# A change to a kernel

A Trainium2 kernel in raw Bass. Each change is traced through the code before it is run; then its result is given, and at the end why.

## The inputs

From the reference program:

~~~python
D_MODEL = 1024
BATCH = 1
SEQ = 1024
DEPTH = 2
DEC_BATCH = 1
DEC_SEQ = 32
PAST_LEN = 128
CHUNK = 64
N_META = 16
HEAD_DIM = 64
N_HEADS = 8
N_KV_HEADS = 2
N_GROUPS = N_HEADS // N_KV_HEADS
IDX_HEADS = 4
IDX_DIM = 64
ROT_DIM = HEAD_DIM // 4
ROPE_THETA = 500000.0
CONV_DIM = D_MODEL // 2
CONV_WIDTH = 3
D_FF = 4 * D_MODEL
TOPK_MAX = 256
Q_BLOCK = 128
EPS = 1e-6
Q_COLS = N_HEADS * HEAD_DIM
KV_COLS = N_KV_HEADS * HEAD_DIM
END_Q = Q_COLS
END_K = END_Q + KV_COLS
END_V = END_K + KV_COLS
END_IQ = END_V + IDX_HEADS * IDX_DIM
END_IK = END_IQ + IDX_DIM
END_IW = END_IK + IDX_HEADS
END_CB = END_IW + CONV_DIM
END_CC = END_CB + CONV_DIM
END_CX = END_CC + CONV_DIM
END_GA = END_CX + D_MODEL
D_IN = END_GA + D_MODEL
kernel_name = "hybrid_dsa_shortconv_stream_step"
_drawn_inputs = setup_inputs
def setup_inputs(seed: int = 0) -> dict:
    key = jax.random.key(seed)
    ks = jax.random.split(key, 16)
    f32 = jnp.float32
    def nrm(k, shape, scale):
        return jax.random.normal(k, shape, f32) * scale
    return {
        "x_prompt": nrm(ks[0], (BATCH, SEQ, D_MODEL), 1.0),
        "x_sample": nrm(ks[1], (DEC_BATCH, DEC_SEQ, D_MODEL), 1.0),
        "cache_k": nrm(ks[2], (DEPTH, DEC_BATCH, PAST_LEN, N_KV_HEADS, HEAD_DIM), 1.0),
        "cache_v": nrm(ks[3], (DEPTH, DEC_BATCH, PAST_LEN, N_KV_HEADS, HEAD_DIM), 1.0),
        "cache_kidx": nrm(ks[4], (DEPTH, DEC_BATCH, PAST_LEN, IDX_DIM), 1.0),
        "state_conv": nrm(ks[5], (DEPTH, DEC_BATCH, CONV_WIDTH - 1, CONV_DIM), 1.0),
        "meta_tokens": nrm(ks[6], (N_META, D_MODEL), 1.0),
        "norm_gains": 1.0 + nrm(ks[7], (DEPTH, 4, D_MODEL), 0.05),
        "w_in": nrm(ks[8], (DEPTH, D_MODEL, D_IN), D_MODEL ** -0.5),
        "conv_w": nrm(ks[9], (DEPTH, CONV_WIDTH, CONV_DIM), CONV_WIDTH ** -0.5),
        "w_attn_out": nrm(ks[10], (DEPTH, Q_COLS, D_MODEL), Q_COLS ** -0.5),
        "w_conv_out": nrm(ks[11], (DEPTH, CONV_DIM, D_MODEL), CONV_DIM ** -0.5),
        "w_o": nrm(ks[12], (DEPTH, D_MODEL, D_MODEL), D_MODEL ** -0.5),
        "w_up": nrm(ks[13], (DEPTH, D_MODEL, D_FF), D_MODEL ** -0.5),
        "w_down": nrm(ks[14], (DEPTH, D_FF, D_MODEL), D_FF ** -0.5),
    }
def setup_inputs(seed=0):
    import zlib
    import numpy as np
    out = dict(_drawn_inputs(seed))
    spreads = {}
    factors = {}
    for name, (base, spread) in spreads.items():
        noise = np.random.default_rng([zlib.crc32(name.encode()), seed]).standard_normal(out[name].shape)
        drawn = base * np.exp(spread * noise) if base else spread * noise
        out[name] = __import__('jax').numpy.asarray(drawn.astype(out[name].dtype))
    for name, factor in factors.items():
        out[name] = (out[name] * factor).astype(out[name].dtype)
    return out
~~~

## The kernel

This version passes the check below. Parts that the changes do not touch are left out, as marked.

~~~python
import numpy as np
import concourse.bass as bass
from concourse import mybir
from contextlib import ExitStack
F32, F32R, U32, BF16 = mybir.dt.float32, mybir.dt.float32r, mybir.dt.uint32, mybir.dt.bfloat16
I32 = mybir.dt.int32
ALU, ACT, AX = mybir.AluOpType, mybir.ActivationFunctionType, mybir.AxisListType
P = 128
D_MODEL, SEQ, DEPTH, DEC_SEQ, PAST = 1024, 1024, 2, 32, 128
CHUNK, N_META, HD, NH, NKV, NIDX, ROT = 64, 16, 64, 8, 2, 4, 16
CONV, D_FF, TOPK_P, TOPK_S, EPS = 512, 4096, 256, 40, 1e-6
GROUP = NH // NKV
KT = D_MODEL // P
META0, NEW0 = SEQ, SEQ + N_META
NTOK = SEQ + N_META + DEC_SEQ
T, NCH = 1074, 3
CW = T // NCH
PAST0, NKEY = NTOK, NTOK + PAST
SPECIAL = SEQ // P
MS = N_META + DEC_SEQ
ORDER = [SPECIAL] + list(range(SPECIAL))
ROWS = [P] * SPECIAL + [MS]
C_IK, C_K, C_V, C_IW = 768, 832, 960, 1088
QC, QG = 1092, 364
# ... lines 25 to 33 left out
EXT = [N_META + P * (i + 1) for i in range(SPECIAL)] + [MS + PAST]
RANKED = [SPECIAL] + list(range(1, SPECIAL))
SC_OFF, MB_OFF = {}, {}
_o = 0
for _t in RANKED:
    SC_OFF[_t] = _o
    _o += EXT[_t]
SC_COLS = _o
_o = 0
for _t in ORDER:
    MB_OFF[_t] = _o
    _o += EXT[_t]
MB_COLS = _o
BIG = 1e30
BITS = 31
def pieces(t):
    if t == SPECIAL:
        return [(0, META0, EXT[t])]
    out, c = [(0, META0, N_META)], N_META
    while c < EXT[t]:
        n = min(512 - c % 512, EXT[t] - c)
# ... lines 55 to 57 left out
def key_tiles(t):
    if t == SPECIAL:
        return [(0, META0, MS, SPECIAL), (MS, PAST0, PAST, SPECIAL + 1)]
    return [(N_META + P * j, P * j, P, j) for j in range(t + 1)] + [(0, META0, N_META, SPECIAL)]
def row_pieces(t):
    return pieces(t) if EXT[t] <= 1024 else [(0, 0, 512), (512, 512, 512)]
NGRP = 9 * NKV
ROW_UNITS = [(i, g) for i in range(NGRP) for g in range(0 if EXT[ORDER[i // NKV]] <= 1024 else -1, GROUP)]
ROW_NO = {u: k for k, u in enumerate(ROW_UNITS)}
NROW = len(ROW_UNITS)
LONG = max(EXT)
CONST_COLS = {"gain": DEPTH * 4 * KT, "convw": DEPTH * 3 * 4, "state": DEPTH * 4 * 2,
              "rcos": 9 * ROT, "rsin": 9 * ROT, "negk": 8, "posk": 8, "adm": EXT[SPECIAL], "ident": P}
def build(nc, d):
    ctx = ExitStack()
    with ctx:
        names = set()
        def sem(name):
            assert name not in names
            names.add(name)
            return ctx.enter_context(nc.semaphore(name))
# ... lines 79 to 84 left out
        def region(nbytes):
            o = top[0]
            top[0] = (o + nbytes + 31) // 32 * 32
            assert top[0] <= nc.sbuf_usable_end, top[0]
            return o
        def at(name, shape, dt, offset):
            return nc.alloc_sbuf_tensor_at(name, shape, dt, offset=offset)
# ... lines 92 to 94 left out
        r_x = region(KT * T * 4 + 160)
        r_a = region(2 * KT * QC * 4)
        r_h = region(2 * KT * T * 4)
        r_q = region(10 * 256 * 4 + 2 * NKEY * 4)
        r_w = region(4 * 1024 * 4)
        X = at("X", [P, KT, T], F32, r_x)
        SC = at("SC", [P, SC_COLS], F32, r_x)
        MB = at("MB", [P, MB_COLS], BF16, r_x + SC_COLS * 4)
        SB = at("SB", [P, QC], F32, r_x + SC_COLS * 4 + MB_COLS * 2 + 32)
        assert SC_COLS * 4 + MB_COLS * 2 + 32 + QC * 4 <= KT * T * 4 + 160
        GA = at("GA", [P, 2, T], F32, r_x)
        GB = at("GB", [P, 2, T], F32, r_x + 2 * ROW)
        MA = at("MA", [P, T], F32, r_x + 4 * ROW)
        MBB = at("MBB", [P, T], F32, r_x + 5 * ROW)
        MM = at("MM", [P, 2, T], F32, r_x + 6 * ROW)
        WQ = at("WQ", [P, 2, KT, QC], F32R, r_a)
        A = at("A", [P, 2, KT, T], F32R, r_a)
        CU = at("CU", [P, 1080], F32, r_a)
        CY = at("CY", [P, T], F32, r_a + 1080 * 4)
        CB = at("CB", [P, T], F32, r_a + 1080 * 4 + ROW)
        CC = at("CC", [P, T], F32, r_a + KT * T * 4)
        GS = at("GS", [P, 2, T], F32, r_a + KT * T * 4 + ROW)
        H = at("H", [P, 2, KT, T], F32R, r_h)
        HN = at("HN", [P, KT, T], F32, r_h + KT * T * 4)
        KS = at("KS", [P, 4, NKEY], F32R, r_h)
        r_k = r_h + 16 * NKEY
        QS = at("QS", [P, 3, NH, P], F32R, r_k)
        PA = at("PA", [P, 2 * GROUP, LONG], F32, r_k + 12288)
        PB = at("PB", [P, GROUP, LONG], F32, r_x)
        O2 = at("O2", [P, 2, 2, P], F32, r_k + 12288 + 2 * GROUP * LONG * 4)
# ... lines 125 to 131 stand in the diff
        RS = at("RS", [P, T], F32, r_q + 3 * ROW)
        W = at("W", [P, 2, 2, KT, P], F32R, r_w)
        ST = at("ST", [P, NBLK, P], F32R, r_w)
        R0 = at("R0", [P, EXT[7]], F32, r_w + NBLK * P * 4)
        KH = at("KH", [P, 4, P], F32R, r_w + NBLK * P * 4 + 4160)
        assert NBLK * P * 4 + 4160 + 2048 <= 16384 and EXT[7] * 4 <= 4160
        r_m = r_x + SC_COLS * 4
        R1 = at("R1", [P, EXT[7]], F32, r_m)
        QH = at("QH", [P, NH, P], F32R, r_m + 4160)
        PR = at("PR", [P, 3, PAST], F32, r_m + 4160 + 4096)
# ... lines 142 to 148 stand in the diff
        RAW = own("RAW", [P, 2, QC], F32)
        IQ = own("IQ", [P, 4, P], F32R)
        RT = own("RT", [P, 2, NROT, ROT], F32)
        WI = own("WI", [P, 2, NIDX], F32)
        CST = own("CST", [P, sum(CONST_COLS.values())], F32)
        cst, _c = {}, 0
        for k, n in CONST_COLS.items():
            cst[k] = CST[:, _c:_c + n]
            _c += n
        SQRT = own("SQRT", [P, 1], F32)
        identr = own("identr", [P, P], F32R)
        ones = own("ones", [P, P], F32)
        MEAN = own("MEAN", [P, 3, 9], F32)
# ... lines 162 to 166 left out
        LEAST = own("LEAST", [P, 3 * GROUP], F32)
        TAIL = own("TAIL", [P, GROUP], F32)
        DEN = own("DEN", [P, 3 * GROUP], F32)
        RDEN = own("RDEN", [P, 3 * GROUP], F32)
        CO = own("CO", [P, 4, 4], F32)
        PS = ctx.enter_context(nc.psum_tensor("PS", [P, 8, 512], F32))
        def bank(b, n=3):
            return PS[:, b:b + n, 0:CW]
        def ch(ap):
            return ap.rearrange("p (c n) -> p c n", c=NCH)
        flat = PS[:, :, :].rearrange("p b n -> p (b n)")
# ... lines 178 to 184 left out
        slab_done = sem("slab_done")
        x_stored = sem("x_stored")
        xt_in = [sem("xt_in0"), sem("xt_in1")]
        sq_made, sq_added = sem("sq_made"), sem("sq_added")
        sums_done, std_done, rs_done, rs_bcast, rs_copied, norm_used = (
            sem("sums_done"), sem("std_done"), sem("rs_done"), sem("rs_bcast"), sem("rs_copied"),
            sem("norm_used"))
        h_hi, h_lo = sem("h_hi"), sem("h_lo")
        h2_lo = sem("h2_lo")
        x_new = sem("x_new")
        past_in, past_hi, past_lo = sem("past_in"), sem("past_hi"), sem("past_lo")
        past_stored = sem("past_stored")
        proj_done, sb_copied, roped, st_hi, st_lo = (
# ... lines 198 to 204 stand in the diff
        topk_step = sem("topk_step")
        gates_drained, gates_stored = sem("gates_drained"), [sem("gates_stored0"), sem("gates_stored1")]
# ... lines 207 to 213 stand in the diff
        o_made, o_hi, o_lo = sem("o_made"), sem("o_hi"), sem("o_lo")
        pads_zero, mask0 = sem("pads_zero"), sem("mask0")
        rs_step = sem("rs_step")
        gate_in = [sem("gate_in0"), sem("gate_in1")]
        half_done = sem("half_done")
        half_drained, merge_step, merge_drained, m_hi, m_lo = (
            sem("half_drained"), sem("merge_step"), sem("merge_drained"), sem("m_hi"), sem("m_lo"))
        wo_drained = sem("wo_drained")
        up_scaled = sem("up_scaled")
        up_drained, up_sq, a_hi, a_lo = sem("up_drained"), sem("up_sq"), sem("a_hi"), sem("a_lo")
        acc_zero, down_drained = sem("acc_zero"), sem("down_drained")
        y_out = sem("y_out")
        N_TOPK = 8 + 11 + 11 * BITS + 1 + 8 * 7 + 1
        STEPS = [(a, kv, kt) for a in range(9) for kv in range(NKV) for kt in range(len(key_tiles(ORDER[a])))]
        NU = len(STEPS)
        ENDS = [u + 1 for u, (_, _, kt) in enumerate(STEPS) if u + 1 == NU or STEPS[u + 1][2] == 0]
        block = ctx.enter_context(nc.Block())
        @block.sync
        def _(sp):
            sp.dma_start(CST[:, :], d["consts"]).then_inc(inputs_in, 16)
            for l in range(DEPTH):
                for k in range(KT):
                    sp.wait_ge(raw_split, l * NRAW + k + 1)
                    sp.dma_start(RAW[:, k % 2, :], d["w_qkv"][bass.ds(l * KT + k, 1), :, :]
                                 .rearrange("a p c -> p (a c)")).then_inc(raw_in[k % 2], 16)
                with sp.Fori(0, NSLAB // 2) as g:
                    for s in range(2):
                        sp.wait_ge(raw_split, l * NRAW + KT + g * 2 + s + 1)
                        sp.dma_start(RAW[:, s, 0:KT * P],
                                     d["w_slab"][bass.ds(l * NSLAB + g * 2 + s, 1), :, :]
# ... lines 244 to 254 left out
        def _(g_):
# ... lines 256 to 301 left out
        def _(pe):
# ... lines 303 to 307 left out
            def slab_step(s, b0, act, k, first, last):
                for w, a in ((0, 0), (0, 1), (1, 0)):
                    for c in range(NCH):
                        mm = nc.tensor.matmul(PS[:, b0 + c, 0:CW], W[:, s, w, k, :],
# ... lines 312 to 324 left out
            def sums(n):
                pe.wait_ge(sq_added, (n + 1) * KT)
                for t in range(9):
                    m = ROWS[t] if t < 8 else T - SEQ
                    last = nc.tensor.matmul(PS[0:m, 6, t:t + 1], SS[:, t * P:t * P + m], ones[:, 0:1],
                                            start=True, stop=True)
                last.then_inc(sums_done, 1)
            def broadcast(n, b0=0):
                for t in range(9):
                    pe.wait_ge(rs_done, n * 9 + t + 1)
                    m = ROWS[t] if t < 8 else T - SEQ
# ... lines 336 to 344 left out
            for l in range(DEPTH):
                norm(l * 4)
                pe.wait_ge(rs_copied, (l * 4 + 1) * 2)
                def proj(n, ks=range(KT)):
                    if n >= 9:
                        return
                    t = ORDER[n]
                    m = ROWS[t]
                    if n and 0 in ks:
                        pe.wait_ge(sb_copied, l * 9 + n)
                    for k in ks:
# ... lines 356 to 359 left out
                        for a, w in ((0, 0), (0, 1), (1, 0)):
                            for b in range(3):
                                last = nc.tensor.matmul(PS[0:m, b, 0:QG], H[:, a, k, t * P:t * P + m],
# ... lines 363 to 367 left out
                def turn(n, blocks, b0, evacs):
                    m = ROWS[ORDER[n]]
                    if evacs:
                        pe.wait_ge(turned_out, l * 36 + evacs)
                    for i, blk in enumerate(blocks):
# ... lines 373 to 376 left out
                def scores(n, h):
                    t = ORDER[n]
                    m = ROWS[t]
                    if t not in RANKED:
                        return
                    j = RANKED.index(t)
# ... lines 383 to 425 left out
                            pe.wait_ge(idx_relu, (l + 1) * 32)
                        else:
                            jj, ww = divmod(i - 2, 3)
                            if ww == 0:
                                pe.wait_ge(cc_drained, l * 4 + jj + 1)
                            else:
                                pe.wait_ge(conv_drained, l * 8 + 2 * jj + ww)
                        slab(l, i, i % 2, 3 * (i % 2), H)
                with pe.Fori(0, NGATE // 2) as g:
                    for s in range(2):
                        slab_in(l, S_GATE + g * 2 + s)
                        pe.wait_ge(conv_drained, l * 8 + 7 + s)
                        pe.wait_ge(gates_drained, l * NGATE + g * 2 + s + 1)
# ... lines 439 to 455 stand in the diff
                        if q < 0:
                            pe.wait_ge(tail_masked, (l * NKV + before % NKV + 1) * GROUP)
                        else:
                            pe.wait_ge(masked, (l * NGRP + before) * GROUP + q + 1)
                    c0 = 1024 * (k % 2)
                    if g < 0:
                        units = [(q, N_META * q, META0, N_META) for q in range(GROUP)]
                    else:
                        units = [(g, dst, key, w) for dst, key, w in row_pieces(t)]
                    for q, dst, key, w in units:
                        for x in range(2):
                            last = nc.tensor.matmul(flat[0:m, c0 + dst:c0 + dst + w],
                                                    QS[:, a % 3, GROUP * kv + q, 0:m],
                                                    KS[:, 2 * kv + x, key:key + w],
                                                    start=(x == 0), stop=(x == 1))
                    last.then_inc(logit_done, 1)
                def turn_p(u):
                    a, kv, kt = STEPS[u]
                    t, i = ORDER[a], NKV * a + kv
                    m = ROWS[t]
                    dst, _, w, _ = key_tiles(t)[kt]
                    if u >= 2:
                        pe.wait_ge(pt_made, l * NU + u - 1)
                    for g in range(GROUP):
                        if kt == 0:
                            pe.wait_ge(p_ready, (l * NGRP + i) * GROUP + g + 1)
                        last = nc.tensor.transpose(PS[0:w, 4 + u % 2, g * m:(g + 1) * m],
                                                   prob(i, g)[0:m, dst:dst + w], cst["ident"][0:m, 0:m])
                    last.then_inc(turned_p, 1)
                def values(u):
                    a, kv, kt = STEPS[u]
                    t = ORDER[a]
                    m = ROWS[t]
                    _, _, w, vt = key_tiles(t)[kt]
# ... lines 490 to 496 stand in the diff
                for i, g in ROW_UNITS:
                    if i < 2:
                        logits(i, g)
                turn_p(0)
                for u, (a, kv, kt) in enumerate(STEPS):
                    i, n = NKV * a + kv, len(key_tiles(ORDER[a]))
                    for j, g in ROW_UNITS:
                        if j == i + 2 and min(max(g, 0), n - 1) == kt:
                            logits(j, g)
                    if u + 1 < NU:
                        turn_p(u + 1)
                    values(u)
                with pe.Fori(0, NMERGE // 2) as g:
                    for s in range(2):
                        pe.wait_ge(conv_lo, (l + 1) * 4)
                        pe.wait_ge(masked, (l + 1) * NGRP * GROUP)
# ... lines 513 to 580 left out
        def _(act):
            def copy(out, in_):
                return nc.scalar.activation(out, in_, ACT.Copy)
# ... lines 584 to 587 left out
            def std(n, b0=0):
                nc.scalar.activation(SQRT[:, :], cst["ident"][:, 0:1], ACT.Sqrt).then_inc(act_self, 1)
                act.wait_ge(sums_done, n + 1)
                nc.scalar.activation(MEAN[:, 0, 0:8], PS[:, 6, 0:8], ACT.Copy,
                                     scale=1.0 / D_MODEL, bias=EPS).then_inc(act_self, 1)
                nc.scalar.activation(MEAN[0:T - SEQ, 0, 8:9], PS[0:T - SEQ, 6, 8:9], ACT.Copy,
# ... lines 594 to 597 left out
                copy(RS[:, 0:SEQ], flat[:, b0 * 512:b0 * 512 + SEQ]).then_inc(rs_copied, 1)
                o = CW if b0 else SEQ
                copy(RS[:, SEQ:T], flat[:, o:o + T - SEQ]).then_inc(rs_copied, 1)
            def split_h(l):
                for j in range(KT):
                    act.wait_ge(norm_used, l * 3 * KT + j + 1)
                    copy(H[:, 0, j, :], HN[:, j, :]).then_inc(h_hi, 1)
# ... lines 605 to 614 left out
            act.wait_ge(inputs_in, 16)
            copy(identr[:], cst["ident"][:]).then_inc(consts_ready, 1)
            for s_ in (gates_drained, wo_drained, up_drained):
                act.sem_inc(s_, 2)
            for s_ in (gates_stored[0], gates_stored[1], conv_out):
                act.sem_inc(s_, 16)
            act.sem_inc(x_new, KT)
            for l in range(DEPTH):
                for j in range(KT):
                    act.wait_ge(x_in[j // 2], 16)
                    act.wait_ge(x_new, l * 2 * KT + j + 1)
                    square(l * 4, j)
                for j in range(KT):
# ... lines 628 to 634 stand in the diff
                act.dma_start(PR[:, :, :], d["past_k"][bass.ds(l, 1)].rearrange("a p x n -> p (a x) n"))\
                   .then_inc(past_in, 16)
                act.wait_ge(past_in, (l + 1) * 32)
                copy(IK[:, 0, PAST0:NKEY], PR[:, 0, :]).then_inc(past_hi, 1)
                copy(KH[:, 0:4:2, :], PR[:, 1:3, :]).then_inc(past_hi, 1)
                def relu_scores(n, h):
                    m, t = ROWS[ORDER[n]], ORDER[n]
                    if t not in RANKED:
                        return
                    j = RANKED.index(t)
                    act.wait_ge(idx_done, l * 32 + 4 * j + h + 1)
                    if 4 * j + h >= 2:
                        act.wait_ge(idx_added, l * 32 + 4 * j + h - 1)
                    dst = (R0, R1)[h % 2]
                    nc.scalar.activation(dst[0:m, 0:EXT[t]], flat[0:m, 2560:2560 + EXT[t]], ACT.Relu)\
                        .then_inc(idx_relu, 1)
                def copy_out(n):
                    if n >= 9:
                        return
                    m, nn = ROWS[ORDER[n]], l * 9 + n
                    act.wait_ge(proj_done, nn + 1)
                    if n:
                        act.wait_ge(st_lo, nn * 3)
                        act.wait_ge(wi_copied, nn)
                        act.wait_ge(cache_out, nn * 16)
                        act.wait_ge(v_put, nn)
                    copy(SB[0:m, :].rearrange("p (b c) -> p b c", b=3), PS[0:m, 0:3, 0:QG])\
                        .then_inc(sb_copied, 1)
                def put_v(n):
                    if n >= 9:
# ... lines 665 to 671 stand in the diff
                        return
                    t, m, nn = ORDER[n], ROWS[ORDER[n]], l * 9 + n
                    act.wait_ge(roped, nn + 1)
                    act.dma_start(d["kvi"][bass.ds(l, 1), t * P:t * P + m, :].rearrange("a m c -> (a m) c"),
                                  SB[0:m, C_IK:C_IW]).then_inc(cache_out, 16)
                    if n:
                        act.wait_ge(turned, l * 27 + 3 * n)
                    copy(ST[0:m, 0:12, 0:HD],
                         SB[0:m, 0:C_IK].rearrange("p (h c) -> p h c", c=HD)).then_inc(st_hi, 1)
                    for half in range(2):
                        copy(ST[0:m, 12:18:2, half * HD:(half + 1) * HD],
                             SB[0:m, C_IK:C_V].rearrange("p (h c) -> p h c", c=HD)).then_inc(st_hi, 1)
                copy_out(0)
                act.wait_ge(past_lo, (l + 1) * 2)
                act.dma_start(d["ks_keep"][:, :, PAST0:NKEY], KH[:, :, :].bitcast(F32)).then_inc(past_stored, 16)
                put_v(0)
                stage(0)
                for n, t in enumerate(ORDER):
                    m, nn = ROWS[t], l * 9 + n
# ... lines 691 to 697 left out
                    copy(IQ[:, :, 0:m], PS[:, 3, :].rearrange("p (h n) -> p h n", h=4)[:, :, 0:m])\
                        .then_inc(turned_out, 1)
                    copy(IK[:, :, t * P:t * P + m],
                         PS[:, 4, 0:2 * P].rearrange("p (h n) -> p h n", h=2)[:, :, 0:m])\
# ... lines 702 to 704 left out
                    copy(QH[:, :, 0:m], flat[:, 1536:2560].rearrange("p (h n) -> p h n", h=NH)[:, :, 0:m])\
# ... lines 706 to 712 left out
                    copy(KH[:, :, 0:m], PS[:, 3, :].rearrange("p (h n) -> p h n", h=4)[:, :, 0:m])\
# ... lines 714 to 719 left out
                def conv_hi_copy(j):
                    act.wait_ge(conv_drained, l * 8 + 2 * j + 2)
                    copy(A[:, 0, 4 + j, :], CB[:, :]).then_inc(conv_hi, 1)
                for j in range(4):
# ... lines 724 to 726 left out
                    copy(ch(CC[:, :]), bank(3 * (3 * j % 2))).then_inc(cc_drained, 1)
# ... lines 728 to 731 left out
                act.dma_start(d["conv_o"][bass.ds(l, 1)].rearrange("a p j c -> p (a j) c"), CO[:, :, :])\
                   .then_inc(conv_out, 16)
                with act.Fori(0, NGATE // 2) as g:
                    for s in range(2):
                        act.wait_ge(slab_done, l * NSLAB + S_GATE + g * 2 + s + 1)
                        act.wait_ge(gates_stored[s], (l * 8 + g + 1) * 16)
                        nc.scalar.activation(ch(GS[:, s, :]), bank(3 * s), ACT.Sigmoid)\
                            .then_inc(gates_drained, 1)
                        act.wait_ge(gates_drained, l * NGATE + g * 2 + s + 3)
                        act.dma_start(d["gates"][bass.ds(g * 2 + s, 1), :, :]
                                      .rearrange("a p c -> p (a c)"), GS[:, s, :])\
                            .then_inc(gates_stored[s], 16)
                act.wait_ge(slab_done, l * NSLAB + S_MERGE)
                act.wait_ge(ks_stored, (l + 1) * 9 * 16)
                act.wait_ge(qs_stored, (l + 1) * 9 * 16)
                def q_load(a):
# ... lines 748 to 757 stand in the diff
                    act.wait_ge(o_made, (l * 18 + i + 1) * 2)
                    copy(A[:, 0, 2 * kv:2 * kv + 2, t * P:t * P + m], O2[:, i % 2, :, 0:m]).then_inc(o_hi, 1)
                def exponent(i, g):
                    t, c = ORDER[i // NKV], i % 3 * GROUP + g
                    m, row = ROWS[t], prob(i, g)[0:ROWS[t], 0:EXT[t]]
                    act.wait_ge(masked, (l * NGRP + i) * GROUP + g + 1)
                    nc.scalar.activation(row, row, ACT.Exp, bias=LEAST[0:m, c:c + 1], scale=-1.0,
                                         accum_out=DEN[0:m, c:c + 1]).then_inc(exp_done, 1)
                for g in range(GROUP):
                    exponent(0, g)
                i = 0
                for u, (a, kv, kt) in enumerate(STEPS):
                    t, now = ORDER[a], NKV * a + kv
                    m, w, n = ROWS[t], key_tiles(t)[kt][2], len(key_tiles(t))
                    if kv == 0 and kt == 0 and 0 < a < 7:
                        q_load(a + 2)
# ... lines 774 to 776 left out
                    copy(PT[0:w, u % 3, 0:GROUP * m], PS[0:w, 4 + u % 2, 0:GROUP * m]).then_inc(pt_made, 1)
                    for g in range(GROUP):
# ... lines 779 to 786 left out
                def gate_load(i, s):
                    for buf, i0 in ((GA, 0), (GB, 8)):
                        act.dma_start(buf[:, s, :], d["gates"][bass.ds(i0 + i, 1), :, :]
                                      .rearrange("a p c -> p (a c)")).then_inc(gate_in[s], 16)
                def merge_tile(g, s, more):
                    n = l * NMERGE + g * 2 + s
                    act.wait_ge(merge_step, n + 1)
                    copy(H[:, 0, bass.ds(g * 2 + s, 1), :].rearrange("p a n -> p (a n)"), MM[:, s, :])\
# ... lines 795 to 806 left out
                for s in range(2):
                    n = l * NMERGE + NMERGE - 2 + s
                    act.wait_ge(merge_step, n + 1)
                    copy(H[:, 0, NMERGE - 2 + s, :], MM[:, s, :]).then_inc(m_hi, 1)
                with act.Fori(0, NWO // 2) as g:
                    for s in range(2):
# ... lines 813 to 815 left out
                        copy(X[:, bass.ds(g * 2 + s, 1), :].rearrange("p a (c n) -> p (a c) n", c=NCH),
# ... lines 817 to 819 left out
                for j in range(KT):
                    act.wait_ge(x_new, (l * 2 + 1) * KT + j + 1)
                    nc.scalar.activation(H[:, 0, j, :], X[:, j, :], ACT.Copy,
                                         scale=cst["gain"][:, bass.ds(l * 32 + 16 + j, 1)]).then_inc(h_hi, 1)
# ... lines 824 to 826 left out
                with act.Fori(0, NFB) as b:
                    with act.Fori(0, 4) as g:
                        for s in range(2):
# ... lines 830 to 835 left out
                            copy(A[:, 0, bass.ds(g * 2 + s, 1), :].rearrange("p a n -> p (a n)"),
# ... lines 837 to 846 left out
        def _(dve):
# ... lines 848 to 858 left out
            def inv_rms(n):
# ... lines 860 to 869 left out
                for t in range(9):
                    m = ROWS[t] if t < 8 else T - SEQ
                    V_.tensor_scalar(DN[0:m, t, 0:m], cst["ident"][0:m, 0:m], MEAN[0:m, 2, t:t + 1], 2.0,
                                     ALU.mult, ALU.mult).then_inc(rs_done, 1)
            def scale_row(l, w, j):
                V_.scalar_tensor_tensor(X[:, j, :] if w % 2 else HN[:, j, :], X[:, j, :], cst["gain"][:, bass.ds(l * 32 + w * 8 + j, 1)],
# ... lines 876 to 886 left out
            def lo_row(l, j):
                dve.wait_ge(x_new, (l * 2 + 1) * KT + j + 1)
                dve.wait_ge(h_hi, (l * 2 + 1) * KT + j + 1)
                V_.scalar_tensor_tensor(H[:, 1, j, :], X[:, j, :], cst["gain"][:, bass.ds(l * 32 + 16 + j, 1)],
# ... lines 891 to 898 left out
                    V_.tensor_tensor(X[:, j, :], X[:, j, :], XT[:, j, :], ALU.add).then_inc(x_new, 1)
                    if w == 0 and j:
                        lo_row(l, j - 1)
                if w == 0:
                    lo_row(l, KT - 1)
            V_.memset(MEAN[:, :, :], 1.0)
            V_.memset(CNT[:], 0.0).then_inc(consts_ready, 1)
            for s_ in (a_lo, down_drained):
                dve.sem_inc(s_, 2)
            for s_ in (merge_drained, half_drained):
                dve.sem_inc(s_, 1)
            dve.wait_ge(inputs_in, 16)
            for l in range(DEPTH):
# ... lines 912 to 918 stand in the diff
                                 ALU.subtract).then_inc(past_lo, 1)
                V_.tensor_tensor(KH[:, 1:4:2, :], PR[:, 1:3, :], KH[:, 0:4:2, :].bitcast(F32),
                                 ALU.subtract).then_inc(past_lo, 1)
                def rotate(n):
                    if n >= 9:
                        return
                    t, m, nn = ORDER[n], ROWS[ORDER[n]], l * 9 + n
                    heads = SB[0:m, 0:NROT * HD].rearrange("p (h c) -> p h c", c=HD)
                    cos = cst["rcos"][0:m, t * ROT:(t + 1) * ROT].unsqueeze(1).broadcast_to([m, NROT, ROT])
                    sin = cst["rsin"][0:m, t * ROT:(t + 1) * ROT].unsqueeze(1).broadcast_to([m, NROT, ROT])
                    hr = ROT // 2
                    dve.wait_ge(sb_copied, nn + 1)
                    V_.tensor_tensor(RT[0:m, 0, :, :], heads[:, :, 0:ROT], cos, ALU.mult).then_inc(rope_step, 1)
                    V_.tensor_tensor(RT[0:m, 1, :, 0:hr], heads[:, :, hr:ROT], sin[:, :, 0:hr],
# ... lines 933 to 937 left out
                    V_.tensor_copy(WI[0:m, n % 2, :], SB[0:m, C_IW:QC]).then_inc(wi_copied, 1)
# ... lines 939 to 941 left out
                def lo_parts(n):
                    if n >= 9:
                        return
                    m, nn = ROWS[ORDER[n]], l * 9 + n
                    dve.wait_ge(roped, nn + 1)
                    dve.wait_ge(st_hi, (nn + 1) * 3)
                    V_.tensor_tensor(ST[0:m, 0:12, HD:P], SB[0:m, 0:C_IK].rearrange("p (h c) -> p h c", c=HD),
                                     ST[0:m, 0:12, 0:HD].bitcast(F32), ALU.subtract).then_inc(st_lo, 1)
                    for half in range(2):
                        V_.tensor_tensor(ST[0:m, 13:18:2, half * HD:(half + 1) * HD],
                                         SB[0:m, C_IK:C_V].rearrange("p (h c) -> p h c", c=HD),
                                         ST[0:m, 12:18:2, 0:HD].bitcast(F32), ALU.subtract).then_inc(st_lo, 1)
                def add_scores(n, h):
                    t, m = ORDER[n], ROWS[ORDER[n]]
                    if t not in RANKED:
                        return
                    j = RANKED.index(t)
                    row = SC[0:m, SC_OFF[t]:SC_OFF[t] + EXT[t]]
# ... lines 960 to 962 left out
                    src = (R0, R1)[h % 2][0:m, 0:EXT[t]]
# ... lines 964 to 980 left out
                def by_segment(pick, b0):
                    for c, nb, lo, hi, col in segs:
                        n = nb * (hi - lo)
                        o, x = (ap.rearrange("p (c n) -> p c n", c=nb) for ap in pick(c * CW + lo, col, n))
                        last = V_.tensor_tensor(o, PS[:, b0 + c:b0 + c + nb, lo:hi], x, ALU.mult)
                    return last
                def conv_input(j):
                    st = cst["state"][:, bass.ds(l * 8 + j * 2, 2)]
                    cw = [cst["convw"][:, bass.ds(l * 12 + w * 4 + j, 1)] for w in range(3)]
# ... lines 990 to 1019 left out
                k_ = [0]
                def did(ins):
                    ins.then_inc(topk_step, 1)
                    k_[0] += 1
                def settled():
                    dve.wait_ge(topk_step, l * N_TOPK + k_[0])
                def row(t):
                    return SC[0:ROWS[t], SC_OFF[t]:SC_OFF[t] + EXT[t]]
                dve.wait_ge(idx_added, (l + 1) * 32)
                did(V_.tensor_tensor(row(SPECIAL), row(SPECIAL), cst["adm"][0:MS, :], ALU.add))
                for t in RANKED[1:]:
                    did(V_.memset(SC[0:CHUNK, SC_OFF[t] + EXT[t] - CHUNK:SC_OFF[t] + EXT[t]], -BIG))
                settled()
                def count(c, t, at_least, op):
                    m = ROWS[t]
                    did(V_.tensor_scalar(PASS[0:m, SC_OFF[t]:SC_OFF[t] + EXT[t]], row(t), at_least, cst["negk"][0:m, c:c + 1],
                                         op, ALU.add, accum_out=CNT[0:m, c:c + 1]))
                for c, t in enumerate(RANKED):
# ... lines 1038 to 1046 left out
                for b in range(BITS - 1, -1, -1):
                    did(V_.scalar_tensor_tensor(TC[:], TU[:], 1 << b, TX[:], ALU.bitwise_or, ALU.bitwise_xor))
                    settled()
                    for c, t in enumerate(RANKED):
                        count(c, t, TC[0:ROWS[t], c:c + 1].bitcast(F32), ALU.is_ge)
                    settled()
                    did(V_.tensor_scalar(TC[:], CNT[:], 0.0, float(1 << b), ALU.is_ge, ALU.mult))
                    settled()
                    did(V_.tensor_tensor(TU[:], TU[:], TC[:], ALU.bitwise_or))
                    j, step = divmod(BITS - 1 - b - 1, 3)
                    if b < BITS - 1 and step == 0 and 1 <= j <= 4:
                        conv_lo_part(j - 1)
                    if b < BITS - 1 and step < 2 and j < 4:
                        (conv_input, conv_gate)[step](j)
                    settled()
                did(V_.tensor_tensor(TC[:], TU[:], TX[:], ALU.bitwise_xor))
                settled()
                dve.wait_ge(cache_out, (l + 1) * 9 * 16)
                dve.wait_ge(qs_stored, (l + 1) * 9 * 16)
# ... lines 1066 to 1079 stand in the diff
                                                  ALU.add, ALU.max))
                        settled()
                        did(V_.tensor_tensor_scan(rank[:, 0:MS], eq[:, 0:MS], eq[:, 0:MS], rank[:, e - 1:e],
                                                  ALU.add, ALU.max))
# ... lines 1084 to 1096 stand in the diff
                def mask_row(i, g):
                    a = i // NKV
                    t, k = ORDER[a], ROW_NO[i, g]
                    m, c0, c = ROWS[t], 1024 * (k % 2), i % 3 * GROUP + g
                    dve.wait_ge(logit_done, l * NROW + k + 1)
                    if i >= 3:
                        dve.wait_ge(turned_p, l * NU + ENDS[i - 3])
                    if g < 0:
                        for q in range(GROUP):
                            last = V_.tensor_tensor_reduce(
                                prob(i, q)[0:m, 0:N_META], flat[0:m, c0 + N_META * q:c0 + N_META * (q + 1)],
                                MB[0:m, MB_OFF[t]:MB_OFF[t] + N_META], -HD ** -0.5, 3e38, ALU.add, ALU.min,
                                TAIL[0:m, q:q + 1])
                            last.then_inc(tail_masked, 1)
                        return
                    first, w = row_pieces(t)[0][1], sum(w for _, _, w in row_pieces(t))
                    lo, start = EXT[t] - w, 3e38
                    if lo:
                        dve.wait_ge(tail_masked, (l * NKV + i % NKV) * GROUP + g + 1)
                        start = TAIL[0:m, g:g + 1]
                    V_.tensor_tensor_reduce(prob(i, g)[0:m, lo:lo + w], flat[0:m, c0:c0 + w],
                                            MB[0:m, MB_OFF[t] + lo:MB_OFF[t] + lo + w], -HD ** -0.5, start,
                                            ALU.add, ALU.min, LEAST[0:m, c:c + 1]).then_inc(masked, 1)
                def normalise(i, g):
                    t, c, n = ORDER[i // NKV], i % 3 * GROUP + g, (l * NGRP + i) * GROUP + g + 1
                    m, row_ = ROWS[t], prob(i, g)[0:ROWS[t], 0:EXT[t]]
# ... lines 1123 to 1126 left out
                def outputs(i):
                    a, kv = divmod(i, NKV)
                    m = ROWS[ORDER[a]]
# ... lines 1130 to 1132 left out
                    for odd in range(2):
                        o = PS[0:HD, 6 + kv, 0:GROUP * m].rearrange("p (g o m) -> p g o m", o=2, m=m)
                        V_.tensor_copy(O2[odd * HD:(odd + 1) * HD, i % 2, :, 0:m], o[:, :, odd, :])\
                            .then_inc(o_made, 1)
                def o_lo_part(i):
                    a, kv = divmod(i, NKV)
                    t, m = ORDER[a], ROWS[ORDER[a]]
                    dve.wait_ge(o_hi, l * 18 + i + 1)
                    V_.tensor_tensor(A[:, 1, 2 * kv:2 * kv + 2, t * P:t * P + m], O2[:, i % 2, :, 0:m],
                                     A[:, 0, 2 * kv:2 * kv + 2, t * P:t * P + m].bitcast(F32),
                                     ALU.subtract).then_inc(o_lo, 1)
                for i, g in ROW_UNITS:
                    if i < 2:
                        mask_row(i, g)
                for g in range(GROUP):
                    normalise(0, g)
                for i in range(NGRP + 1):
                    for g in range(-1, GROUP):
                        if (i + 2, g) in ROW_NO:
# ... lines 1152 to 1162 stand in the diff
                        dve.wait_ge(half_done, n + 1)
                        dve.wait_ge(gate_in[s], (l * 4 + g + 1) * 32)
                        V_.tensor_tensor(ch(MBB[:, :]), bank(3), ch(GB[:, s, :]), ALU.mult)\
                            .then_inc(merge_drained, 1)
                        dve.wait_ge(slab_done, l * NSLAB + S_MERGE + g * 2 + s + 1)
                        V_.tensor_tensor(ch(MA[:, :]), bank(0), ch(GA[:, s, :]), ALU.mult)\
                            .then_inc(half_drained, 1)
                        dve.wait_ge(merge_drained, n + 2)
                        dve.wait_ge(half_drained, n + 2)
                        V_.tensor_tensor(MM[:, s, :], MA[:, :], MBB[:, :], ALU.add).then_inc(merge_step, 1)
                        dve.wait_ge(merge_step, n + 1)
                        dve.wait_ge(m_hi, n + 1)
                        V_.tensor_tensor(H[:, 1, bass.ds(g * 2 + s, 1), :].rearrange("p a n -> p (a n)"),
                                         MM[:, s, :],
                                         H[:, 0, bass.ds(g * 2 + s, 1), :].bitcast(F32)
# ... lines 1178 to 1187 left out
                def up(b):
                    with dve.Fori(0, 4) as g:
                        for s in range(2):
                            i = l * 32 + b * 8 + g * 2 + s
                            jj = bass.ds(g * 2 + s, 1)
# ... lines 1193 to 1202 left out
                def down(b, j, s):
                    row_ = X[:, bass.ds(j, 1), :].rearrange("p a (c n) -> p (a c) n", c=NCH)
# ... lines 1205 to 1222 left out
def _consts():
# ... lines 1224 to 1229 left out
    for t in range(9):
        m = ROWS[t]
# ... lines 1232 to 1236 left out
    adm = np.full((P, EXT[SPECIAL]), -BIG, np.float32)
# ... lines 1238 to 1241 left out
def _arrays(x_prompt, x_sample, cache_k, cache_v, cache_kidx, state_conv, meta_tokens,
# ... lines 1243 to 1245 left out
    x[0:SEQ], x[META0:NEW0], x[NEW0:NTOK] = x_prompt[0], meta_tokens, x_sample[0]
    a = {"xT": x.reshape(T, KT, P).transpose(2, 1, 0)}
    ends = np.cumsum([NH * HD, NKV * HD, NKV * HD, NIDX * HD, HD, NIDX, CONV, CONV, CONV, D_MODEL])
# ... lines 1249 to 1263 left out
    a["past_v"] = cache_v[:, 0]
# ... lines 1265 to 1270 left out
OUTS = {"yT": (P, KT, T), "kvi": (DEPTH, NTOK, C_IW - C_IK), "conv_o": (DEPTH, P, 4, 4)}
def program(nc, arrays):
# ... lines 1273 to 1277 left out
    d["ks_keep"] = nc.dram_tensor("ks_keep", (P, 4, NKEY), F32, kind="Internal").ap()
    d["gates"] = nc.dram_tensor("gates", (NGATE, P, T), F32, kind="Internal").ap()
    build(nc, d)
def kernel(**inputs):
# ... lines 1282 to 1289 left out
    def stream(c0, c1, heads):
        z = kvi[:, :, c0:c1].reshape((DEPTH, NTOK) + heads)
        return (np.concatenate([z[:, META0:NEW0], z[:, 0:SEQ]], 1)[:, None], z[:, None, NEW0:NTOK])
    ki, k, v = stream(0, 64, (HD,)), stream(64, 192, (NKV, HD)), stream(192, 320, (NKV, HD))
    conv = [co[..., 2 * i:2 * i + 2].transpose(0, 3, 2, 1).reshape(DEPTH, 1, 2, CONV) for i in range(2)]
    return (y[None, 0:SEQ], y[None, NEW0:NTOK], k[0], v[0], ki[0], conv[0], k[1], v[1], ki[1], conv[1])
~~~

## The check

Each version is built for the chip and then run in the instruction-level simulator with its race detector on. The run must end, and the outputs must be finite and agree with the reference within bounds. A version can fail by a data race, a semaphore race, a deadlock, NaN or inf, wrong values, a read of memory that it has not written, or a refusal by the build. The simulator fills memory that was never written with NaN and refuses most reads of bytes that still belong to an earlier tile.

## Change 1, to the kernel above

~~~diff
--- before.py
+++ after.py
@@ -125,7 +125,7 @@
         assert 16 * NKEY + 12288 + 2 * GROUP * LONG * 4 + 2048 <= 2 * KT * T * 4 and GROUP * LONG <= SC_COLS
         def prob(i, g):
             return PA[:, i % 3 * GROUP + g, :] if i % 3 < 2 else PB[:, g, :]
-        V = at("V", [P, 10, NKV, P], F32, r_q)
+        V = at("V", [P, 10, NKV, HD], F32, r_q)
         IK = at("IK", [P, 2, NKEY], F32R, r_q + 10 * 256 * 4)
         SQ = at("SQ", [P, 2, T], F32, r_q)
         SS = at("SS", [P, T], F32, r_q + 2 * ROW)
@@ -142,7 +142,8 @@
         assert 4160 + 4096 + 3 * PAST * 4 <= MB_COLS * 2
         PASS = at("PASS", [P, SC_COLS], BF16, r_q + 10 * 256 * 4)
         assert SC_COLS * 2 <= 2 * NKEY * 4
-        RANK = at("RANK", [P, EXT[7]], F32, r_q + 10 * 256 * 4)
+        RANK = at("RANK", [P, EXT[7]], F32, r_q + 10 * NKV * HD * 4)
+        assert 10 * NKV * HD + EXT[7] <= 10 * 256
         PT = at("PT", [P, 3, 512], F32, r_q + 10 * 256 * 4)
         XT = at("XT", [P, KT, T], F32, r_h)
         DN = at("DN", [P, 9, P], F32, r_a + 2 * KT * QC * 4 - 9 * P * 4)
@@ -198,7 +199,7 @@
             sem("proj_done"), sem("sb_copied"), sem("roped"), sem("st_hi"), sem("st_lo"))
         rope_step, wi_copied = sem("rope_step"), sem("wi_copied")
         cache_out = sem("cache_out")
-        v_put, v_ones = sem("v_put"), sem("v_ones")
+        v_put = sem("v_put")
         turned, turned_out = sem("turned"), sem("turned_out")
         qs_stored, ks_stored = sem("qs_stored"), sem("ks_stored")
         idx_done, idx_relu, idx_added = sem("idx_done"), sem("idx_relu"), sem("idx_added")
@@ -207,7 +208,7 @@
         cc_drained, conv_drained, conv_step = sem("cc_drained"), sem("conv_drained"), sem("conv_step")
         conv_hi, conv_lo, conv_out = sem("conv_hi"), sem("conv_lo"), sem("conv_out")
         conv_tap = sem("conv_tap")
-        qs_in, ks_in = [sem("qs_in0"), sem("qs_in1"), sem("qs_in2")], [sem("ks_in0"), sem("ks_in1")]
+        qs_in, ks_in = [sem("qs_in0"), sem("qs_in1"), sem("qs_in2")], [sem("ks_in0"), sem("ks_in1"), sem("ks_in2")]
         logit_done, masked, tail_masked = sem("logit_done"), sem("masked"), sem("tail_masked")
         exp_done, rden_made, p_ready = sem("exp_done"), sem("rden_made"), sem("p_ready")
         turned_p, pt_made, pv_done = sem("turned_p"), sem("pt_made"), sem("pv_done")
@@ -439,17 +440,14 @@
                         slab(l, g, s, 3 * s, H)
                 pe.wait_ge(gates_drained, (l + 1) * NGATE + 2)
                 pe.wait_ge(v_put, (l + 1) * 9)
-                pe.wait_ge(v_ones, l + 1)
                 pe.wait_ge(past_in, (l + 1) * 32)
-                pe.wait_ge(mask0, (l + 1) * 2)
-                pe.wait_ge(topk_step, (l + 1) * N_TOPK)
                 def logits(i, g):
                     a, kv = divmod(i, NKV)
                     t = ORDER[a]
                     m, k = ROWS[t], ROW_NO[i, g]
                     if kv == 0 and (i, g - 1) not in ROW_NO:
-                        if a < 2:
-                            pe.wait_ge(ks_in[a], (l + 1) * 16)
+                        if a in (0, 1, 3):
+                            pe.wait_ge(ks_in[(a + 1) // 2], (l + 1) * 16)
                         pe.wait_ge(qs_in[a % 3], (l * 3 + a // 3 + 1) * 16)
                     if k >= 2:
                         before, q = ROW_UNITS[k - 2]
@@ -490,7 +488,7 @@
                     pe.wait_ge(pt_made, l * NU + u + 1)
                     if kt == 0 and a > 0:
                         pe.wait_ge(o_made, (l * NGRP + NKV * (a - 1) + kv + 1) * 2)
-                    nc.tensor.matmul(PS[:, 6 + kv, 0:GROUP * m], V[0:w, vt, kv, :],
+                    nc.tensor.matmul(PS[0:HD, 6 + kv, 0:GROUP * m], V[0:w, vt, kv, :],
                                             PT[0:w, u % 3, 0:GROUP * m],
                                      start=(kt == 0), stop=(kt == len(key_tiles(t)) - 1))\
                         .then_inc(pv_done, 1)
@@ -628,7 +626,7 @@
                     keep(j)
                 std(l * 4)
                 act.wait_ge(rs_bcast, l * 4 + 1)
-                act.dma_start(V[:, 9, :, 0:HD], d["past_v"][bass.ds(l, 1)].rearrange("a p x n -> p (a x) n"))\
+                act.dma_start(V[:, 9, :, :], d["past_v"][bass.ds(l, 1)].rearrange("a p x n -> p (a x) n"))\
                    .then_inc(past_in, 16)
                 split_h(l)
                 act.wait_ge(x_stored, (l * 2 + 1) * KT * 16)
@@ -665,7 +663,7 @@
                         return
                     t, m, nn = ORDER[n], ROWS[ORDER[n]], l * 9 + n
                     act.wait_ge(sb_copied, nn + 1)
-                    copy(V[0:m, t, :, 0:HD], SB[0:m, C_V:C_IW].rearrange("p (v c) -> p v c", v=NKV))\
+                    copy(V[0:m, t, :, :], SB[0:m, C_V:C_IW].rearrange("p (v c) -> p v c", v=NKV))\
                         .then_inc(v_put, 1)
                 def stage(n):
                     if n >= 9:
@@ -748,10 +746,9 @@
                     m = ROWS[ORDER[a]]
                     act.dma_start(QS[:, a % 3, :, 0:m].bitcast(F32), d["qs_keep"][ORDER[a], :, :, 0:m])\
                         .then_inc(qs_in[a % 3], 16)
-                for i, cols in enumerate((slice(META0, NKEY), slice(0, META0))):
+                for i, cols in enumerate((slice(META0, NKEY), slice(0, 2 * P), slice(2 * P, META0))):
                     act.dma_start(KS[:, :, cols].bitcast(F32), d["ks_keep"][:, :, cols]).then_inc(ks_in[i], 16)
                     q_load(i)
-                q_load(2)
                 def o_hi_copy(i):
                     a, kv = divmod(i, NKV)
                     t, m = ORDER[a], ROWS[ORDER[a]]
@@ -912,7 +909,6 @@
                 add_square(l * 4, KT - 1)
                 inv_rms(l * 4)
                 dve.wait_ge(rs_bcast, l * 4 + 1)
-                V_.memset(V[:, :, :, HD:P], 1.0).then_inc(v_ones, 1)
                 normed_split(l, 0, l * 2)
                 dve.wait_ge(past_hi, (l + 1) * 2)
                 V_.tensor_tensor(IK[:, 1, PAST0:NKEY], PR[:, 0, :], IK[:, 0, PAST0:NKEY].bitcast(F32),
@@ -1066,14 +1062,18 @@
                 V_.memset(MB[:, MB_OFF[0]:MB_OFF[0] + EXT[0]], 0.0).then_inc(mask0, 1)
                 dve.wait_ge(mask0, l * 2 + 1)
                 V_.memset(MB[0:CHUNK, MB_OFF[0] + N_META + CHUNK:MB_OFF[0] + EXT[0]], -BIG).then_inc(mask0, 1)
-                for c, t in enumerate(RANKED):
-                    m, e = ROWS[t], EXT[t]
-                    mask, eq, rank = MB[0:m, MB_OFF[t]:MB_OFF[t] + e], SB[0:m, 0:e], RANK[0:m, 0:e]
+                def mask_views(t):
+                    m, e, c = ROWS[t], EXT[t], RANKED.index(t)
+                    return m, e, c, MB[0:m, MB_OFF[t]:MB_OFF[t] + e], SB[0:m, 0:e], RANK[0:m, 0:e]
+                def mask_count(t):
+                    m, e, c, mask, eq, _ = mask_views(t)
                     kth = TC[0:m, c:c + 1].bitcast(F32)
                     did(V_.tensor_scalar(mask, row(t), kth, cst["negk"][0:m, c:c + 1], ALU.is_gt, ALU.add,
                                          accum_out=CNT[0:m, c:c + 1]))
                     did(V_.tensor_scalar(eq, row(t), kth, None, ALU.is_equal))
                     settled()
+                def mask_rank(t):
+                    m, e, c, _, eq, rank = mask_views(t)
                     did(V_.tensor_scalar(NEED[0:m, c:c + 1], CNT[0:m, c:c + 1], -1.0, None, ALU.mult))
                     if t == SPECIAL:
                         did(V_.tensor_tensor_scan(rank[:, MS:e], eq[:, MS:e], eq[:, MS:e], 0.0,
@@ -1084,13 +1084,21 @@
                     else:
                         did(V_.tensor_tensor_scan(rank, eq, eq, 0.0, ALU.add, ALU.max))
                     settled()
+                def mask_keep(t):
+                    m, e, c, mask, eq, rank = mask_views(t)
                     did(V_.scalar_tensor_tensor(eq, rank, NEED[0:m, c:c + 1], eq, ALU.is_le, ALU.mult))
                     settled()
                     did(V_.scalar_tensor_tensor(mask, mask, 1.0, eq, ALU.subtract, ALU.add))
                     settled()
+                def mask_big(t):
+                    mask = mask_views(t)[3]
                     did(V_.tensor_scalar(mask, mask, BIG, None, ALU.mult))
                     settled()
-                assert k_[0] == N_TOPK, (k_[0], N_TOPK)
+                for t in RANKED[:-2]:
+                    mask_count(t)
+                    mask_rank(t)
+                    mask_keep(t)
+                    mask_big(t)
                 dve.wait_ge(gates_stored[0], (l + 1) * 8 * 16 + 16)
                 dve.wait_ge(gates_stored[1], (l + 1) * 8 * 16 + 16)
                 V_.memset(A[:, :, 0:4, NTOK:T].bitcast(F32), 0.0).then_inc(pads_zero, 1)
@@ -1152,11 +1160,14 @@
                             mask_row(i + 2, g)
                         if g == 0 and i:
                             outputs(i - 1)
+                        if g == 1 and 6 <= i < 14:
+                            (mask_count, mask_rank, mask_keep, mask_big)[(i - 6) % 4](RANKED[-2 + (i - 6) // 4])
                         if g == 2 and i > 1:
                             o_lo_part(i - 2)
                         if g >= 0 and i + 1 < NGRP:
                             normalise(i + 1, g)
                 o_lo_part(9 * NKV - 1)
+                assert k_[0] == N_TOPK, (k_[0], N_TOPK)
                 with dve.Fori(0, NMERGE // 2) as g:
                     for s in range(2):
                         n = l * NMERGE + g * 2 + s
~~~

### Trace

1. The hunks in order.
 - `V` goes to `[P, 10, NKV, HD]`.
 - `RANK` moves to r_q + 5120 with a new assert.
 - `v_ones` is removed (semaphore, PE wait, memset). `ks_in` gets three semaphores.
 - PE drops its waits on `mask0` and `topk_step`. `logits` waits on `ks_in` at a = 0, 1, 3.
 - The value matmul writes `PS[0:HD, 6 + kv]`.
 - The `past_v` DMA and `put_v` now fill the whole last dimension of V.
 - The KS load becomes three DMAs, and `q_load(2)` joins the loop.
 - The mask code is cut into four functions. Six tiles run before attention. `RANKED[-2:]` (t = 6, 7) run inside the DVE unit loop at i = 6..13, g == 1. The `N_TOPK` assert moves.

2. Space in r_q. V takes 10·2·64·4 = 5120 bytes. RANK takes 1040·4 = 4160, so bytes 5120..9280. PT starts at 10240. The assert gives 1280 + 1040 = 2320 ≤ 2560. RANK no longer meets PT, which is live during attention.

3. Does V[:, 9] at bytes 4608..5120 hit a live SQ (0..8592)? The DMA follows `act.wait_ge(rs_bcast, l * 4 + 1)`. The broadcast follows PE's `sums`, which waits `sq_added` for all KT squares. The SQ reads are over, so that wait closes it.

4. V without ones. `outputs` reads `PS[0:HD, 6 + kv, ...]`, exactly the rows now written, and the division uses `DEN` from `accum_out`. The matmul's stationary operand has 64 columns and its output 64 partitions, which is legal. Rows `V[0:w]` with w = 48 or 16 for tile 8 are filled by `put_v` with m = 48, and tile 9 by the DMA under `past_in`. PE keeps the waits on `v_put` and `past_in`.

5. KS. Tile a = 0 needs META0..NKEY (ks_in[0]). a = 1 and 2 need keys up to 128 and 256 (ks_in[1], columns 0..256). a = 3 is t = 2 and needs 384 (ks_in[2]); (3+1)//2 = 2. Each semaphore gets 16 per layer and is waited for at (l+1)·16. `q_load(0..2)` still runs once each, so the `qs_in` counts stand.

6. Removed PE waits. Logits write PSUM banks 0..3 and read QS and KS. The masks are read only by DVE in `mask_row`. The mask chain uses SC, MB, SB, RANK, CNT and TC, none of which PE writes. `gates_drained` still guards the slab banks. No PE operand depends on `mask0`.

7. Counts. Tile 8 gives 2 + 1 + 2 + 1 + 1 + 1 = 8 steps, and the others 7 each: 8 + 7·7 = 57 = 8·7 + 1. This agrees with `N_TOPK`, and all eight tiles are processed before the assert.

8. Are the late masks ready in time? (i−6)//4 = 0 for i = 6..9 picks RANKED[-2] = 6, and 1 for i = 10..13 picks 7. Tile 6 is a = 7, units 14 and 15, whose first `mask_row` is in iteration 12, after `mask_big(6)` at i = 9. Tile 7 is units 16 and 17, first masked in iteration 14, after i = 13. The destination masks are in time.

9. Their sources: does `row(t)` still hold scores at i = 6 and 10? `SC` is at r_x, and so is `PB = at("PB", [P, GROUP, LONG], F32, r_x)`. EXT is 144, 272, 400, 528, 656, 784, 912, 1040 and 176 for tile 8. SC_OFF is: tile 8 at 0, t1 176, t2 448, t3 848, t4 1376, t5 2032, t6 2816, t7 3728, end 4768. PB covers columns 0..4160, with group g at 1040·g. So row 6 (2816..3728) and the start of row 7 lie under PB.

10. First use of PB: `prob(i, g)` gives PB when i % 3 == 2.
 - Unit 2 (t0, 144 columns) is masked in iteration 0. Its g = 3 writes 3120..3264, inside row 6.
 - Unit 5 (t1, 272) writes 3120..3392 in iteration 3.
 - `mask_count(6)` runs in iteration 6. It reads 272 columns holding probabilities instead of index scores, and counts and compares them with `kth`.
 The mask for tile 6 is therefore built from wrong data on any schedule. Before the change every mask read SC before the first `mask_row`.

11. Is that read at i = 6 at least ordered? Unit 5's last accesses are covered: `mask_row(8, 0)` in iteration 6 waits `turned_p` at ENDS[5], and PE had waited `p_ready` for unit 5. Unit 8's g = 0 and 1 are at 0..528 and 1040..1568, and g = 2 at 2080..2608, all clear of row 6; `mask_row(8, 3)` comes later on DVE. Stale content, but ordered.

12. Now `mask_count(7)`, iteration 10, g == 1, reading 3728..4768. Unit 11 is a = 5, t = 4, EXT 656. `prob(11, 3)` is PB columns 3120..3776, which covers 3728..3776 of row 7. `mask_row(11, 3)` wrote it in iteration 9. `mask_row(12, 1)` just before waits `logit_done` for (12, 1), whose logits waited `masked` of (11, 3), so the DVE write is settled.

13. ACT then rewrites the same row in place: `nc.scalar.activation(row, row, ACT.Exp, ...)` in `exponent(11, 3)`, released by `masked` alone. What orders it with the DVE read? In iteration 10 before g == 1, DVE has run `normalise(11, 0)`, which needs at most that group's exponent, `outputs(9)`, and `mask_row(12, 0)` and (12, 1). `normalise(11, 3)` comes two turns later. The logits of (12, 1) follow `values` of unit 10's kt = 0, whose `pt_made` copy stands before ACT's `for g in range(GROUP)` loop. The prologue exponentiates only unit 0, so ACT runs one unit ahead; lines 779-786, with the exact placement, are left out. Nothing printed makes DVE wait for `exponent(11, 3)`, nor ACT wait for `mask_count(7)`. Engines run independently and meet only through semaphores, as the Trainium skill's architecture page says. ScalarE writes 48 columns that VectorE is reading.

14. Remaining places. SB (`eq`) starts at byte 19072 + 9824 + 32 = 28928 of r_x, past PB's 16640. RANK meets no probability buffer. Both are clean.

15. Forecast. Two faults share one cause, SC rows read after PB has reused them. Wrong masks for tiles 6 and 7 are certain, but show only when outputs are compared. The unordered pair `exponent(11, 3)` / `mask_count(7)` is met during layer 0, so the race detector should report first. If the hidden ACT lines happened to order it, the result would be wrong values instead.

Verdict before the run: it fails with a data race (chance of passing: 3 in 100).

### Result

The version read memory that it had not written, or went out of bounds.

~~~text
RuntimeError: Attempt to read data for sbuf tensor SC_50 (id: 7) accessed memory that's potentially conflicting with
  - PB_70 (line 91, 
~~~

## Trying a fix

Step 10 found this fault. `SC_50` is read by `mask_count(6)` through `row(t)`, and `PB_70` holds its columns 3120..3392; the message is cut. Repair: pack PB's groups by EXT, so unit 11 ends at 4·656 = 2624, below row 6's 2816, while the masks stay deferred.

~~~diff
--- before.py
+++ after.py
@@ -121,9 +121,11 @@
         QS = at("QS", [P, 3, NH, P], F32R, r_k)
         PA = at("PA", [P, 2 * GROUP, LONG], F32, r_k + 12288)
-        PB = at("PB", [P, GROUP, LONG], F32, r_x)
+        PB = at("PB", [P, GROUP * LONG], F32, r_x)
         O2 = at("O2", [P, 2, 2, P], F32, r_k + 12288 + 2 * GROUP * LONG * 4)
         assert 16 * NKEY + 12288 + 2 * GROUP * LONG * 4 + 2048 <= 2 * KT * T * 4 and GROUP * LONG <= SC_COLS
         def prob(i, g):
-            return PA[:, i % 3 * GROUP + g, :] if i % 3 < 2 else PB[:, g, :]
+            e = EXT[ORDER[i // NKV]]
+            return PA[:, i % 3 * GROUP + g, :] if i % 3 < 2 else PB[:, g * e:(g + 1) * e]
+        assert GROUP * EXT[ORDER[11 // NKV]] <= SC_OFF[RANKED[-2]]
         V = at("V", [P, 10, NKV, HD], F32, r_q)
         IK = at("IK", [P, 2, NKEY], F32R, r_q + 10 * 256 * 4)
~~~

Units 2, 5, 8 and 11 now stay below column 2624, so both late counts read untouched scores, and `exponent(11, 3)` no longer meets row 7. Unit 14 is first written in iteration 12, after `mask_count(7)` in iteration 10. Packed groups overlap other groups of the previous PB unit, but `mask_row` waits for all its transposes. The risk is a left-out line that indexes PB directly, or a second race hidden behind the removed waits. Chance of passing: 85 in 100.

The patched version passed the check.

The run confirms that packing the groups by EXT removes the refused read, and the check found no other fault behind it; the patched version was not run on a chip. It cures the fault, adds no wait and keeps both late masks inside the unit loop. The new assert only guards the layout, and no run tested it alone.

## Why change 1 failed

The deciding rule is the stated check: it refuses most reads, under one name, of bytes that now belong to another tile. `SC` and `PB` both start at `r_x`, so each late read of a score row has to avoid the columns already written as PB. Before the change, every mask was built before the first `mask_row`, and that order alone protected the rows.

A chip would be harmed too, by the code's own addresses: probability-buffer values would be compared with `kth`, giving a wrong mask for tile 6 (not run).

The trace in hindsight. Steps 9 and 10 found the cause with correct numbers. The error is in step 15: "Wrong masks for tiles 6 and 7 are certain, but show only when outputs are compared." The first half of that sentence holds; the second half is false. It treated the overwritten row as merely a wrong value, although step 10 already had the row read under the name SC after PB wrote those bytes. That read comes in iteration 6 on every schedule. The race proposed in steps 12 and 13 lies in iteration 10, so even if real it comes later; the certain read should have been ranked first. For the same reason the forecast that the race detector would report first, its fallback to wrong values, and the verdict of a data race were false.

That race, `exponent(11, 3)` against `mask_count(7)`, was not shown by the failing run. The printed waits do not order the pair, and the placement of `exponent` is left out. The patched version does not have it, because unit 11 stays clear of row 7.

To carry over. When a read is moved later past the first writes of an overlapping buffer, compute the columns each unit writes at its real stride. If the aliases meet, this checker refuses most such reads, even well-ordered ones, before any output is compared.
